# A change to a kernel

A Trainium2 kernel in raw Bass. Each change is traced through the code before it is run; then its result is given, and at the end why.

## The inputs

From the reference program:

~~~python
D_MODEL = 1024
BATCH = 1
SEQ = 256
DEPTH = 2
N_A = DEPTH // 2
N_B = DEPTH - N_A
D_FF = 2816
LRU_WIDTH = D_MODEL
LRU_BLOCKS = 4
LRU_BW = LRU_WIDTH // LRU_BLOCKS
CONV_W = 4
LRU_C = 8.0
N_HEADS = 16
HEAD_DIM = 64
D_ATTN = N_HEADS * HEAD_DIM
Q_BLOCK = 128
EPS = 1e-6
GRID_W = 64
CTX_LEN = 256
FOUR_GROUPS = 4
FOUR_GC = D_MODEL // 8
FOUR_WIDTH = FOUR_GROUPS * FOUR_GC
NA_HEADS = 8
NA_HEAD_DIM = D_MODEL // 16
NA_WIDTH = NA_HEADS * NA_HEAD_DIM
NA_WIN_ROWS = 8
NA_WIN_COLS = 16
POOL_SIZES = (2, 4, 8, 16)
POOL_GC = D_MODEL // len(POOL_SIZES)
MLP_HIDDEN = 4 * D_MODEL
N_MOD = 6
RMS_EPS = 1e-6
N_EVEN = (DEPTH + 1) // 2
N_ODD = DEPTH // 2
_drawn_inputs = setup_inputs
def setup_inputs(seed=0):
    out = dict(first_inputs(seed))
    for name, value in second_inputs(seed + 1).items():
        if name != "x":
            out[name + "_2"] = value
    return out
def setup_inputs(seed=0):
    import zlib
    import numpy as np
    out = dict(_drawn_inputs(seed))
    spreads = {}
    factors = {'ffn1_norm': 8.0,
     'mix_norm': 4.568,
     'a_b_r': 8.0,
     'a_b_i': 8.0,
     'kv_norm': 5.112,
     'k_norm': 8.0,
     'q_norm': 8.0,
     'ffn2_norm': 8.0,
     'norm1_g_2': 7.466,
     'norm2_g_2': 14.7,
     'q_norm_g_2': 24.853,
     'k_norm_g_2': 8.0,
     'rpb_2': 64.0,
     'pool_scale_2': 28.168}
    for name, (base, spread) in spreads.items():
        noise = np.random.default_rng([zlib.crc32(name.encode()), seed]).standard_normal(out[name].shape)
        drawn = base * np.exp(spread * noise) if base else spread * noise
        out[name] = __import__('jax').numpy.asarray(drawn.astype(out[name].dtype))
    for name, factor in factors.items():
        out[name] = (out[name] * factor).astype(out[name].dtype)
    return out
~~~

## The kernel

This version passes the check below. Parts that the changes do not touch are left out, as marked.

~~~python
from contextlib import ExitStack
import numpy as np
from concourse import bass, mybir
F32 = mybir.dt.float32
F32R = mybir.dt.float32r
ALU = mybir.AluOpType
ACT = mybir.ActivationFunctionType
AX_X = mybir.AxisListType.X
P = 128
D = 1024
T = 256
NC = D // P
FF = 2816
FFS = FF // P
MLP = 4096
MLS = MLP // P // 2
CONV = 4
HD = 64
EPS = 1e-6
NMOD = 6
BIG = -1e30
UNIT = 1024
RING = 8
AHEAD = 5
FFU = 4 * FFS + 2
MODG = 6
PHASES = [("ffn0", FFU), ("rec", 8), ("gate", 8), ("r", 2), ("i", 2), ("wout", 8), ("ffn1", FFU),
          ("k", 8), ("v", 8), ("ffn2", FFU), ("q", 8), ("wo", 8), ("ffn3", FFU),
          ("fq2", 8), ("k2", 4), ("v2", 4), ("four", 2), ("woe", 8), ("mlp0", 4 * MLS),
          ("pool", 2), ("mlp1", 4 * MLS)]
AT = {}
_n = 0
for _name, _count in PHASES:
    AT[_name] = _n
    _n += _count
UNITS = _n
assert UNITS % RING == 0
SMALL = ["ffn1_0", "ffn1_1", "mix_0", "mix_1", "kv", "ffn2_0", "ffn2_1", "n1_0", "n1_1", "n2_0", "n2_1",
         "cw0", "cw1", "cw2", "cw3", "cb", "br", "bi", "lam", "pscale"]
COL = {n: NC * i for i, n in enumerate(SMALL)}
# ... lines 41 to 44 left out
NSMALL = COL["kg"] + 4
CC = {"ident": 0, "ones": 128, "tri": 256, "headsum": 384, "stick": 512, "colmask": 896, "headbc": 960}
NCONST = CC["headbc"] + NC * P
NLATE = 1024 + 2 * P
STICK = T + P
TABW = 4 * 6 * HD
TY = {n: NC * i for i, n in enumerate(["cond", "cond2", "negabs", "e", "den", "q", "q2", "poly", "sp8", "nsp8", "relu",
                                       "G1", "Gc", "G2", "H1", "H2", "Gp", "na"])}
OPS = {n: i for i, n in enumerate("ffn0 mix0 y ffn1 kv ffn2 mix1 att ffn3 even mixed mlp0 pooled mlp1".split())}
ACC = {n: i for i, n in enumerate("ffn0 rec gate r i wout ffn1 k v ffn2 q wo ffn3 fq2 k2 v2 woe mlp0 pool mlp1".split())}
RD = {n: i for i, n in enumerate("ffn0 rec gate wout ffn1 k v ffn2 q wo ffn3 fq2 k2 v2 woe mlp0 pool mlp1".split())}
NORMS = "start ffn0 wout ffn1 ctx ffn2 wo ffn3 woe mlp0 pool".split()
NRM = {n: i for i, n in enumerate(NORMS)}
HN = {"k": 0, "q": 1, "q2": 2, "k2": 3}
HNP = {"k": 0, "q": 4, "q2": 8, "k2": 10}
HEAD_BANK = {"k": 0, "q": 4, "q2": 4, "k2": 5}
STEPS = {"ffn0": 0, "ffn1": FFS, "ffn2": 2 * FFS, "ffn3": 3 * FFS, "mlp0": 4 * FFS, "mlp1": 4 * FFS + MLS}
class Signals:
    def __init__(self, sem):
        self.params_in = sem("params_in")
        self.consts_in = sem("consts_in")
        self.x_in = sem("x_in")
        self.ctx_in = sem("ctx_in")
        self.late_in = sem("late_in")
# ... lines 69 to 155 left out
def build(nc, stream, x_in, ctx_in, small, consts, late, cnt, tab, out):
    with ExitStack() as es:
        def sb(name, cols, dt=F32):
            return es.enter_context(nc.sbuf_tensor(name, [P, cols], dt))
        raw = sb("raw", RING * UNIT)
        w_hi = sb("w_hi", RING * UNIT, F32R)
        w_lo = sb("w_lo", RING * UNIT, F32R)
        x_t = sb("x", NC * T)
        u_hi_t = sb("u_hi", NC * 2 * T, F32R)
        u_lo_t = sb("u_lo", NC * 2 * T, F32R)
# ... lines 166 to 176 left out
        psum = es.enter_context(nc.psum_tensor("psum", [P, 8, 512], F32))
        x = x_t[:, :].rearrange("p (k t) -> p k t", k=NC)
        u_hi = u_hi_t[:, :].rearrange("p (k t) -> p k t", k=NC)
        u_lo = u_lo_t[:, :].rearrange("p (k t) -> p k t", k=NC)
# ... lines 181 to 198 left out
        def ck(t, k=NC):
            return t[:, :].rearrange("p (k t) -> p k t", k=k)
        def col(name, k=0, n=1):
            return prm[:, COL[name] + k:COL[name] + k + n]
        def ty(name, k=0, n=1):
            return tiny[:, TY[name] + k:TY[name] + k + n]
        def half(b):
            return slice(b * 512, (b + 1) * 512)
        def bank2(b):
            return psum[:, b, :].rearrange("p (k t) -> p k t", k=2)
        def over2(row):
            return row.unsqueeze(1).broadcast_to([P, 2, T])
        def sem(name):
            return es.enter_context(nc.semaphore(name))
        S = Signals(sem)
        raw_landed = [sem(f"raw_landed{n}") for n in range(RING // 2)]
        tab_in = [sem(f"tab_in{n}") for n in range(2)]
        block = es.enter_context(nc.Block())
        @block.sync
        def _(sp):
            sp.dma_start(prm[:, :], small).then_inc(S.params_in, 16)
            sp.dma_start(x_t[:, :], x_in).then_inc(S.x_in, 16)
            def load(pair, src, i=0):
                slot = pair % (RING // 2)
                sp.dma_start(raw[:, 2 * slot * UNIT:2 * (slot + 1) * UNIT], src).then_inc(raw_landed[slot], 16)
            for pair in range(RING // 2):
                load(pair, stream[pair])
                if pair == 0:
                    sp.dma_start(cst[:, :], consts).then_inc(S.consts_in, 16)
            with sp.Fori(1, UNITS // RING) as i:
                for slot in range(RING // 2):
                    sp.wait_ge(S.lo_ready, RING * i + 2 * slot + 2 - RING)
                    load(slot, stream[i * (RING // 2) + slot])
            sp.wait_ge(S.out_done, 4 * 16)
        @block.gpsimd
        def _(pool):
            gp = nc.gpsimd
            def sum_squares(n):
                for b in range(1, 4):
                    pool.wait_ge(S.sq_ready, 4 * n + b + 1)
                    if b > 1:
                        pool.wait_ge(S.pool_sum, 3 * n + b - 1)
                    a = buf[4][:, half(0)]
                    gp.tensor_tensor(a, a, buf[4][:, half(b)], ALU.add).then_inc(S.pool_sum, 1)
                pool.wait_ge(S.pool_sum, 3 * n + 3)
                gp.tensor_tensor(buf[4][:, 0:T], buf[4][:, 0:T], buf[4][:, T:2 * T], ALU.add).then_inc(S.ssq_ready, 1)
            for n, name in enumerate(NORMS):
                if name == "ctx":
                    pool.dma_start(buf[3][:, :], ctx_in).then_inc(S.ctx_in, 16)
                if name == "woe":
                    pool.wait_ge(S.acc_ready, 4 * ACC["ffn3"] + 4)
                    pool.dma_start(buf5[:, 0:NLATE], late).then_inc(S.late_in, 16)
                    pool.wait_ge(S.v2_turned, 4)
                    pool.dma_start(buf[2][:, 0:TABW], tab[0]).then_inc(tab_in[0], 16)
                    pool.wait_ge(S.mixed_lo, 4)
                    pool.dma_start(buf[4][:, 0:TABW], tab[1]).then_inc(tab_in[1], 16)
                    pool.wait_ge(S.normed, HNP["k2"] + 4)
                    pool.dma_start(cst[:, CC["headbc"]:CC["headbc"] + 4 * T], cnt).then_inc(S.cnt_in, 16)
                sum_squares(n)
        @block.scalar
        def _(act):
            sc = nc.scalar
            nxt = [0]
            def split_hi(c, i=0):
                slot = c % RING
                act.wait_ge(raw_landed[slot // 2], 16 * (c // RING + 1 + i))
                if c >= RING or not isinstance(i, int):
                    act.wait_ge(S.unit_used, RING * i + c - RING + 2)
                u = slice(slot * UNIT, (slot + 1) * UNIT)
                sc.activation(w_hi[:, u], raw[:, u], ACT.Copy).then_inc(S.hi_ready, 1)
            def pump_to(last):
                while nxt[0] <= min(last, UNITS - 1):
                    split_hi(nxt[0])
                    nxt[0] += 1
            def x_updated(name, b):
                if name == "start":
                    act.wait_ge(S.x_in, 16)
                    act.wait_ge(S.params_in, 16)
                else:
                    act.wait_ge(S.acc_read, 4 * RD[name] + b + 1)
            def square(n, src, b):
                if b == 0 and n:
                    act.wait_ge(S.ms_psum, n)
                sc.activation(buf[4][:, half(b)], src[:, half(b)], ACT.Square).then_inc(S.sq_ready, 1)
            def root(n):
                act.wait_ge(S.ms_ready, n + 1)
                sc.activation(root_t[:, 0:T], ms[:, 0:T], ACT.Sqrt).then_inc(S.root_ready, 1)
            def gain_operand(gain, name, norm=True):
                for b in range(4):
                    x_updated(name, b)
                    for k in (2 * b, 2 * b + 1):
                        sc.activation(u_hi[:, k, 0:T], x[:, k, :], ACT.Identity, scale=col(gain, k))\
                          .then_inc(S.operand_hi, 1)
                    if norm:
                        square(NRM[name], x_t, b)
                if norm:
                    root(NRM[name])
            def norm_only(name):
                for b in range(4):
                    x_updated(name, b)
                    square(NRM[name], x_t, b)
                root(NRM[name])
            def buffer_operand(src, ready, base=0):
                for b in range(4):
                    act.wait_ge(ready, base + b + 1)
                    sc.activation(u_hi[:, 2 * b:2 * b + 2, 0:T], ck(src)[:, 2 * b:2 * b + 2, :], ACT.Copy)\
                      .then_inc(S.operand_hi, 2)
            def swiglu(name):
                c0, h0, g0 = AT[name], STEPS[name], MODG * int(name[3])
                assert nxt[0] == c0 + AHEAD
                def copy_rows(g):
                    act.wait_ge(S.mod_rows, g + 1)
                    if not isinstance(g, int) or g:
                        act.wait_ge(S.mod_turned, g)
                    sc.activation(mod_rows, psum[0:4, 6, :], ACT.Copy).then_inc(S.mod_copied, 1)
                def hidden(j, par, c, i=0, n_units=4):
                    act.wait_ge(S.up_scaled, h0 + j + 1)
                    sc.activation(sil, t2[:, 0:T], ACT.Silu).then_inc(S.gated, 1)
                    split_hi(c, i)
                    if n_units > 1:
                        split_hi(c + 1, i)
                    act.wait_ge(S.hid_f32, h0 + j + 1)
                    sc.activation(hid_hi[:, par, 0:T], h32[:, 0:T], ACT.Copy).then_inc(S.hid_hi_ready, 1)
                    for n in range(2, n_units):
                        split_hi(c + n, i)
                for n in range(5):
                    split_hi(c0 + n + AHEAD)
                with act.Fori(0, (FFS - 2) // 4) as i:
                    for s in range(4):
                        hidden(4 * i + s, s % 2, c0 + 5 + 4 * s + AHEAD, 2 * i)
                        if s == 1:
                            copy_rows(g0 + i)
                hidden(FFS - 2, 0, c0 + FFU - 5 + AHEAD)
                hidden(FFS - 1, 1, c0 + FFU - 1 + AHEAD, n_units=1)
                copy_rows(g0 + MODG - 1)
                nxt[0] = c0 + FFU + AHEAD
            def sqrelu(name):
                c0, h0 = AT[name], STEPS[name]
                assert nxt[0] == c0 + AHEAD
                def hidden(j, par):
                    act.wait_ge(S.hid_f32, h0 + j + 1)
                    sc.activation(hid_hi[:, par, :], h32, ACT.Copy).then_inc(S.hid_hi_ready, 1)
                pump_to(c0 + 1 + AHEAD)
                with act.Fori(0, (MLS - 2) // 2) as i:
                    for s in range(2):
                        c = c0 + 2 + 4 * s + AHEAD
                        split_hi(c, i)
                        split_hi(c + 1, i)
                        hidden(2 * i + s, s)
                        split_hi(c + 2, i)
                        split_hi(c + 3, i)
                nxt[0] = c0 + 4 * MLS - 6 + AHEAD
                pump_to(c0 + 4 * MLS - 5 + AHEAD)
                hidden(MLS - 2, 0)
                pump_to(c0 + 4 * MLS - 3 + AHEAD)
                hidden(MLS - 1, 1)
                pump_to(c0 + 4 * MLS - 1 + AHEAD)
            def head_norm(name, t, pieces, w):
                for b in range(pieces):
                    act.wait_ge(S.acc_read, 4 * RD["fq2" if name == "q2" else name] + b + 1 + (2 if name == "q2" else 0))
                    sc.activation(buf[4][:, half(b)], t[:, half(b)], ACT.Square).then_inc(S.head_sq, 1)
            def head_root(name, w):
                act.wait_ge(S.head_ms, HN[name] + 1)
                sc.activation(root_t[0:16, 0:w], ms[0:16, 0:w], ACT.Sqrt).then_inc(S.head_root, 1)
            act.wait_ge(S.params_in, 16)
            sc.activation(ty("cond", n=16), col("cond", n=16), ACT.Silu).then_inc(S.cond_silu, 1)
            act.wait_ge(S.cond_silu, 1)
            sc.activation(cond[:, :, 0:2], ty("cond", n=16).rearrange("p (k c) -> p k c", c=2), ACT.Copy).then_inc(S.cond_hi_ready, 1)
            act.wait_ge(S.lam_abs, 1)
            sc.activation(ty("e", n=NC), ty("negabs", n=NC), ACT.Exp).then_inc(S.lam_exp, 1)
            for b in range(4):
                x_updated("start", b)
                for k in (2 * b, 2 * b + 1):
                    sc.activation(u_hi[:, k, 0:T], x[:, k, :], ACT.Identity, scale=col("ffn1_0", k))\
                      .then_inc(S.operand_hi, 1)
                square(0, x_t, b)
                pump_to(b)
            root(0)
            pump_to(AHEAD - 1)
            swiglu("ffn0")
            gain_operand("mix_0", "ffn0")
            pump_to(AT["rec"] + 7 + 3)
            xc = ck(buf[0])
            for b in range(4):
                act.wait_ge(S.acc_read, 4 * RD["rec"] + b + 1)
                for k in (2 * b, 2 * b + 1):
                    sc.activation(xc[:, k, :], pad[:, k, 0:T], ACT.Identity, bias=col("cb", k), scale=col("cw0", k))\
                      .then_inc(S.conv_first, 1)
            pump_to(AT["gate"] + 7)
            for b in range(4):
                act.wait_ge(S.conv_tap, NC * (CONV - 2) + 2 * b + 2)
                sc.activation(u_hi[:, 2 * b:2 * b + 2, T:2 * T], xc[:, 2 * b:2 * b + 2, :], ACT.Copy)\
                  .then_inc(S.xc_hi, 1)
            pump_to(AT["i"] + 1)
# ... lines 393 to 423 left out
            act.wait_ge(S.acc_ready, 4 * ACC["v"] + 4)
            gain_operand("ffn1_1", "ffn1", norm=False)
            act.wait_ge(S.ctx_in, 16)
            act.wait_ge(S.head_sum, HN["k"] + 1)
# ... lines 428 to 444 left out
            def decay_terms(g):
                act.wait_ge(S.z_masked, g + 1)
                if g:
                    act.wait_ge(S.cum_ready, g)
                sc.activation(sp_t[:, 0:n_att], zs[g % 2][:, 0:n_att], ACT.Abs).then_inc(S.z_abs, 1)
                act.wait_ge(S.z_abs, g + 1)
                sc.activation(sp_t[:, 0:n_att], sp_t[:, 0:n_att], ACT.Exp, scale=-1.0).then_inc(S.e_ready, 1)
                act.wait_ge(S.e_ready, g + 1)
                sc.activation(sp_t[:, 0:n_att], sp_t[:, 0:n_att], ACT.Ln, bias=1.0).then_inc(S.l_ready, 1)
# ... lines 454 to 493 left out
            def na_exp(n):
                act.wait_ge(S.na_max, n + 1)
                e = buf5[:, (n % 2) * 512:(n % 2) * 512 + 512]
                sc.activation(e, e, ACT.Exp, bias=ty("na", 4 * (n % 2) + 1), accum_out=ty("na", 4 * (n % 2) + 2))\
                  .then_inc(S.na_e, 1)
            def na_turn(n):
                h, qt = n // 2, n % 2
                act.wait_ge(S.na_t, n + 1)
                if h >= 2:
                    act.wait_ge(S.na_o, h - 1)
                dst = pt[h % 2].rearrange("p (k q) -> p k q", k=4)[:, :, qt * P:(qt + 1) * P]
                sc.activation(dst, psum[:, 2 + qt, :].rearrange("p (k q) -> p k q", k=4), ACT.Copy)\
                  .then_inc(S.na_tout, 1)
            def na_hi(m):
                act.wait_ge(S.na_o, 2 * m + 2)
                sc.activation(u_hi[:, 4 + m, 0:T], psum[:, 4 + m % 2, 0:T], ACT.Copy).then_inc(S.operand_hi, 1)
# ... lines 510 to 531 left out
            for b in range(4):
                act.wait_ge(S.acc_read, 4 * RD["mlp1"] + b + 1)
                act.dma_start(out[:, half(b)], x_t[:, half(b)]).then_inc(S.out_done, 16)
        @block.vector
        def _(dve):
# ... lines 537 to 539 left out
            def link(ins):
                chain[0] += 1
                ins.then_inc(S.dve_chain, 1)
                dve.wait_ge(S.dve_chain, chain[0])
            def split_lo(c, i=0):
                dve.wait_ge(S.hi_ready, RING * i + c + 1)
                u = slice((c % RING) * UNIT, (c % RING + 1) * UNIT)
                ve.tensor_tensor(w_lo[:, u], raw[:, u], w_hi[:, u].bitcast(F32), ALU.subtract).then_inc(S.lo_ready, 1)
            def pump_to(last):
                while nxt[0] <= min(last, UNITS - 1):
                    split_lo(nxt[0])
                    nxt[0] += 1
            def acc_ready(name, b):
                dve.wait_ge(S.acc_ready, 4 * ACC[name] + b + 1)
            def inverse_root(m, r, y):
                link(ve.reciprocal(y, r))
                link(ve.scalar_tensor_tensor(r, y, -0.5, m, ALU.mult, ALU.mult))
                link(ve.tensor_tensor(r, r, y, ALU.mult))
                return ve.scalar_tensor_tensor(y, r, 1.5, y, ALU.add, ALU.mult)
            def rms(name):
                n = NRM[name]
                dve.wait_ge(S.ms_psum, n + 1)
                ve.tensor_scalar(ms[:, 0:T], psum[:, 7, 0:T], 1.0 / D, EPS, ALU.mult, ALU.add).then_inc(S.ms_ready, 1)
                dve.wait_ge(S.root_ready, n + 1)
                link(inverse_root(ms[:, 0:T], root_t[:, 0:T], rstd[:, :]))
            def update_x(name, coef=None):
                for b in range(4):
                    acc_ready(name, b)
                    if coef is None or isinstance(coef, float):
                        ins = ve.scalar_tensor_tensor(x_t[:, half(b)], psum[:, b, :], coef or 1.0, x_t[:, half(b)],
                                                      ALU.mult, ALU.add)
                    else:
                        for k in (2 * b, 2 * b + 1):
                            ins = ve.scalar_tensor_tensor(x[:, k, :], bank2(b)[:, k % 2, :], coef(k), x[:, k, :],
                                                          ALU.mult, ALU.add)
                    ins.then_inc(S.acc_read, 1)
            def gain_operand_lo(op, gain, first=0):
                for k in range(first, NC):
                    dve.wait_ge(S.operand_hi, NC * OPS[op] + k + 1)
                    ve.scalar_tensor_tensor(u_lo[:, k, 0:T], x[:, k, :], col(gain, k), u_hif[:, k, 0:T],
                                            ALU.mult, ALU.subtract).then_inc(S.operand_ready, 1)
            def update_and_operand(name, op, gain, coef):
                for b in range(5):
                    if b < 4:
                        acc_ready(name, b)
                        ve.scalar_tensor_tensor(x_t[:, half(b)], psum[:, b, :], coef, x_t[:, half(b)],
                                                ALU.mult, ALU.add).then_inc(S.acc_read, 1)
                    if b:
# ... lines 588 to 591 left out
            def buffer_operand_lo(op, src):
                for b in range(4):
                    dve.wait_ge(S.operand_hi, NC * OPS[op] + 2 * b + 2)
                    ve.tensor_tensor(u_lo[:, 2 * b:2 * b + 2, 0:T], ck(src)[:, 2 * b:2 * b + 2, :],
                                     u_hif[:, 2 * b:2 * b + 2, 0:T], ALU.subtract).then_inc(S.operand_ready, 2)
            def full_norm(src, dst, gain, shift, done):
                for b in range(4):
                    link(ve.tensor_tensor(ck(dst)[:, 2 * b:2 * b + 2, :], src[:, 2 * b:2 * b + 2, :],
                                          over2(rstd[:, :]), ALU.mult))
                    for k in (2 * b, 2 * b + 1):
                        ins = ve.tensor_scalar(ck(dst)[:, k, :], ck(dst)[:, k, :], gain(k), shift(k),
                                               ALU.mult, ALU.add)
                    ins.then_inc(done, 1)
            def swiglu(name):
                c0, h0, g0 = AT[name], STEPS[name], MODG * int(name[3])
                l, j0 = int(name[3]) // 2, 4 * MODG * (int(name[3]) % 2)
                assert nxt[0] == c0 + AHEAD, (name, nxt[0], c0)
                def hidden(j, par, c, i=0, n_units=4):
                    dve.wait_ge(S.up_ready, h0 + j + 1)
                    ve.tensor_tensor(t2.rearrange("p (k t) -> p k t", k=2), bank2(4 + par), over2(rstd[:, :]),
                                     ALU.mult).then_inc(S.up_scaled, 1)
                    split_lo(c, i)
                    dve.wait_ge(S.gated, h0 + j + 1)
                    ve.tensor_tensor(h32[:, 0:T], sil, t2[:, T:2 * T], ALU.mult).then_inc(S.hid_f32, 1)
                    if n_units > 1:
                        split_lo(c + 1, i)
                    dve.wait_ge(S.hid_hi_ready, h0 + j + 1)
                    ve.tensor_tensor(hid_lo[:, par, 0:T], h32[:, 0:T], hid_hif[:, par, 0:T], ALU.subtract)\
                      .then_inc(S.hid_ready, 1)
                    for n in range(2, n_units):
                        split_lo(c + n, i)
                for n in range(5):
                    split_lo(c0 + n + AHEAD)
                with dve.Fori(0, (FFS - 2) // 4) as i:
                    for s in range(4):
                        hidden(4 * i + s, s % 2, c0 + 5 + 4 * s + AHEAD, 2 * i)
                        if s == 2:
                            modulation(l, j0 + 4 * i, g0 + i)
                hidden(FFS - 2, 0, c0 + FFU - 5 + AHEAD)
                hidden(FFS - 1, 1, c0 + FFU - 1 + AHEAD, n_units=1)
                modulation(l, j0 + 4 * MODG - 4, g0 + MODG - 1)
                nxt[0] = c0 + FFU + AHEAD
            def modulation(l, j, g):
                dve.wait_ge(S.mod_turned, g + 1)
                where = bass.ds(j, 4) if not isinstance(j, int) else slice(j, j + 4)
                ve.tensor_reduce(mod[:, l, where, :], psum[:, 7, 0:16].rearrange("p (m t c) -> p m c t", m=4, t=2),
                                 AX_X, ALU.add).then_inc(S.mod_read, 1)
            def modulation_bias(l):
                dve.wait_ge(S.mod_read, 2 * MODG * (l + 1))
                bias = prm[:, COL["bmod"] + 48 * l:COL["bmod"] + 48 * (l + 1)].unsqueeze(2).broadcast_to([P, 48, 2])
                link(ve.tensor_tensor(mod[:, l, :, :], mod[:, l, :, :], bias, ALU.add))
            def part(l, n, k=None, c=0):
                if k is None:
                    return mod[:, l, NC * n:NC * (n + 1), c]
                return mod[:, l, NC * n + k, c:c + 1]
            def scale_gain(dst, l, n, gain, c=0):
                link(ve.scalar_tensor_tensor(ty(dst, n=NC), part(l, n, c=c), 1.0, col(gain, n=NC), ALU.add, ALU.mult))
            def sqrelu(name):
                c0, h0 = AT[name], STEPS[name]
                assert nxt[0] == c0 + AHEAD
                def hidden(j, par, c, i=0):
                    dve.wait_ge(S.up_ready, h0 + j + 1)
                    ve.tensor_scalar(t2, psum[:, 4 + par, :], 0.0, None, ALU.max).then_inc(S.up_scaled, 1)
                    dve.wait_ge(S.up_scaled, h0 + j + 1)
                    ve.tensor_tensor(h32, t2, t2, ALU.mult).then_inc(S.hid_f32, 1)
                    split(c, i)
                    split(c + 1, i)
                    dve.wait_ge(S.hid_hi_ready, h0 + j + 1)
                    ve.tensor_tensor(hid_lo[:, par, :], h32, hid_hif[:, par, :], ALU.subtract).then_inc(S.hid_ready, 1)
                    split(c + 2, i)
                    split(c + 3, i)
                last = min(c0 + 4 * MLS + AHEAD, UNITS)
                def split(c, i):
                    if not isinstance(i, int) or c < last:
                        split_lo(c, i)
                pump_to(c0 + 1 + AHEAD)
                with dve.Fori(0, (MLS - 2) // 2) as i:
                    for s in range(2):
                        hidden(2 * i + s, s, c0 + 2 + 4 * s + AHEAD, i)
                hidden(MLS - 2, 0, c0 + 4 * MLS - 6 + AHEAD)
                hidden(MLS - 1, 1, c0 + 4 * MLS - 2 + AHEAD)
                nxt[0] = last
            def head_norm(name, t, chunks, w, gain, b0):
                n = HN[name]
                dve.wait_ge(S.head_sum, n + 1)
                ve.tensor_scalar(ms[0:16, 0:w], psum[0:16, HEAD_BANK[name], 0:w], 1.0 / HD, EPS, ALU.mult, ALU.add)\
                  .then_inc(S.head_ms, 1)
                dve.wait_ge(S.head_root, n + 1)
                inverse_root(ms[0:16, 0:w], root_t[0:16, 0:w], head_rs[0:16, 0:w]).then_inc(S.head_rs, 1)
                for b in range(chunks * w // 512):
                    dve.wait_ge(S.head_bc, HNP[name] + b + 1)
                    ve.scalar_tensor_tensor(t[:, half(b)], t[:, half(b)], col(gain), psum[:, b0 + b, :],
                                            ALU.mult, ALU.mult).then_inc(S.normed, 1)
            dve.wait_ge(S.cond_hi_ready, 1)
            ve.tensor_tensor(cond[:, :, 2:4], ty("cond", n=16).rearrange("p (k c) -> p k c", c=2), condf[:, :, 0:2],
                             ALU.subtract)\
              .then_inc(S.cond_ready, 1)
            link(ve.tensor_scalar(ty("relu", n=NC), col("lam", n=NC), -1.0, 0.0, ALU.mult, ALU.max))
            link(ve.tensor_scalar(ty("q", n=NC), col("lam", n=NC), 0.0, None, ALU.max))
            link(ve.tensor_tensor(ty("negabs", n=NC), ty("relu", n=NC), ty("q", n=NC), ALU.add))
            ve.tensor_scalar(ty("negabs", n=NC), ty("negabs", n=NC), -1.0, None, ALU.mult).then_inc(S.lam_abs, 1)
            pump_to(0)
            gain_operand_lo("ffn0", "ffn1_0")
            pump_to(3)
            rms("start")
            pump_to(AHEAD - 1)
            dve.wait_ge(S.lam_exp, 1)
            e, den, q, q2, poly = (ty(n, n=NC) for n in ("e", "den", "q", "q2", "poly"))
            link(ve.tensor_scalar(den, e, 2.0, None, ALU.add))
            link(ve.reciprocal(den, den))
            link(ve.tensor_tensor(q, e, den, ALU.mult))
            link(ve.tensor_tensor(q2, q, q, ALU.mult))
            link(ve.tensor_scalar(poly, q2, 1.0 / 15, None, ALU.mult))
            for m in (13, 11, 9, 7, 5, 3):
                link(ve.scalar_tensor_tensor(poly, poly, 1.0 / m, q2, ALU.add, ALU.mult))
            link(ve.scalar_tensor_tensor(poly, poly, 1.0, q, ALU.add, ALU.mult))
            link(ve.scalar_tensor_tensor(poly, poly, 2.0, ty("relu", n=NC), ALU.mult, ALU.add))
            ve.tensor_scalar(ty("sp8", n=NC), poly, 8.0, None, ALU.mult).then_inc(S.lam_ready, 1)
            ve.tensor_scalar(ty("nsp8", n=NC), poly, -8.0, None, ALU.mult).then_inc(S.lam_ready, 1)
            swiglu("ffn0")
            update_and_operand("ffn0", "mix0", "mix_0", 0.5)
# ... lines 713 to 721 left out
            for tap in range(1, CONV):
                for k in range(NC):
                    if tap == 1:
                        dve.wait_ge(S.conv_first, k + 1)
                    else:
                        dve.wait_ge(S.conv_tap, NC * (tap - 2) + k + 1)
                    ve.scalar_tensor_tensor(xc[:, k, :], pad[:, k, tap:tap + T], col(f"cw{tap}", k), xc[:, k, :],
# ... lines 729 to 814 left out
            def heads4(t):
                return t[:, 0:n_att].rearrange("p (h c) -> p h c", h=4)
            def mask_scores(g):
                dve.wait_ge(S.z_ready, g + 1)
                if g >= 2:
                    dve.wait_ge(S.o_ready, g - 1)
                if g == 0:
                    dve.wait_ge(S.consts_in, 16)
                ve.scalar_tensor_tensor(heads4(zs[g % 2]), psum[:, 0:4, 0:STICK], HD ** -0.5,
                                        stick.unsqueeze(1).broadcast_to([P, 4, STICK]), ALU.mult, ALU.add)\
                  .then_inc(S.z_masked, 1)
            def softplus(g):
                dve.wait_ge(S.l_ready, g + 1)
                ve.scalar_tensor_tensor(sp_t[:, 0:n_att], zs[g % 2][:, 0:n_att], 0.0, sp_t[:, 0:n_att],
                                        ALU.max, ALU.add).then_inc(S.sp_ready, 1)
# ... lines 830 to 892 left out
            def na_scores(n):
# ... lines 894 to 907 left out
                link(ve.tensor_reduce(ty("na", a), s, AX_X, ALU.max))
                ve.tensor_scalar(ty("na", a + 1), ty("na", a), -1.0, None, ALU.mult).then_inc(S.na_max, 1)
            def na_normalise(n):
                s = buf5[:, (n % 2) * 512:(n % 2) * 512 + 512]
                a = 4 * (n % 2)
                dve.wait_ge(S.na_e, n + 1)
                link(ve.reciprocal(ty("na", a + 3), ty("na", a + 2)))
                ve.tensor_scalar(s, s, ty("na", a + 3), None, ALU.mult).then_inc(S.na_p, 1)
            def na_lo(m):
                dve.wait_ge(S.operand_hi, NC * OPS["mixed"] + 4 + m + 1)
                ve.tensor_tensor(u_lo[:, 4 + m, 0:T], psum[:, 4 + m % 2, 0:T], u_hif[:, 4 + m, 0:T],
                                 ALU.subtract).then_inc(S.operand_ready, 1)
# ... lines 920 to 935 left out
            W = T + 16
            def pieces(g):
                return [buf[g][:, n * 2 * W:(n + 1) * 2 * W].rearrange("p (k t) -> p k t", k=2) for n in range(3)]
# ... lines 939 to 977 left out
        def _(pe):
            te = nc.tensor
            def unit_ready(c, i=0):
                pe.wait_ge(S.lo_ready, RING * i + c + 1)
            def operand(name, k):
                pe.wait_ge(S.operand_ready, NC * OPS[name] + k + 1)
            def read(name, b):
                pe.wait_ge(S.acc_read, 4 * RD[name] + b + 1)
            def norm_sum(name):
                n = NRM[name]
                pe.wait_ge(S.ssq_ready, n + 1)
                if n == 0:
                    pe.wait_ge(S.consts_in, 16)
                te.matmul(psum[:, 7, 0:T], ones, buf[4][:, 0:T], start=True, stop=True).then_inc(S.ms_psum, 1)
            def product(dst, c, at, hi, lo, first, last):
                w = slice((c % RING) * UNIT + at, (c % RING) * UNIT + at + P)
                ins = te.matmul(dst, w_hi[:, w], hi, start=first, stop=False, skip_group_check=True)
                if begun[0] != c:
                    ins.then_inc(S.unit_used, 1)
                    begun[0] = c
                te.matmul(dst, w_hi[:, w], lo, start=False, stop=False, skip_group_check=True)
                return te.matmul(dst, w_lo[:, w], hi, start=False, stop=last, skip_group_check=True)
            begun = [-1]
            def all_k(c, i, dst, op=None):
                unit_ready(c, i)
                for k in range(NC):
                    if op:
                        operand(op, k)
                    ins = product(dst, c, k * P, u_hi[:, k, 0:T], u_lo[:, k, 0:T], k == 0, k == NC - 1)
                return ins
            def one_k(c, i, hi, lo, b0, first, last, free=None):
                unit_ready(c, i)
                for n in range(NC):
                    if free and n % 2 == 0:
                        free(n // 2)
                    ins = product(bank2(b0 + n // 2)[:, n % 2, :], c, n * P, hi, lo, first and n % 2 == 0, last)
                    if last and n % 2:
                        ins.then_inc(S.acc_ready, 1)
            def project(name, op, b0, free=None, hooks={}):
                for k in range(NC):
                    operand(op, k)
                    one_k(AT[name] + k, 0, u_hi[:, k, 0:T], u_lo[:, k, 0:T], b0, k == 0, k == NC - 1,
                          free if k == 0 else None)
                    if k in hooks:
                        hooks[k]()
            def block_diagonal(name, b0, t0, ready):
                for n in range(4):
# ... lines 1025 to 1033 left out
                    ins.then_inc(S.acc_ready, 1)
            def modulate(c, i, q, g):
                unit_ready(c, i)
                if q == 0 and not (isinstance(g, int) and g == 0):
                    pe.wait_ge(S.mod_copied, g)
                if q == 0 and not isinstance(g, int):
                    pe.wait_ge(S.mod_read, g - 1)
                for kk in range(2):
                    at = slice((c % RING) * UNIT + kk * 512, (c % RING) * UNIT + (kk + 1) * 512)
                    k = 2 * q + kk
                    ins = te.matmul(psum[0:4, 6, :], cond[:, k, :], w_hi[:, at], start=k == 0, stop=False,
                                    skip_group_check=True)
                    if kk == 0:
                        ins.then_inc(S.unit_used, 1)
                    ins = te.matmul(psum[0:4, 6, :], cond[:, k, :], w_lo[:, at], start=False, stop=k == NC - 1,
                                    skip_group_check=True)
                if q == 3:
                    ins.then_inc(S.mod_rows, 1)
            def turn_modulation():
                for m in range(4):
                    ins = te.transpose(psum[:, 7, 4 * m:4 * m + 4], mod_rows[:, m * P:(m + 1) * P], ident[0:4, 0:4])
                ins.then_inc(S.mod_turned, 1)
            def up(c, i, j, par, h0, op=None):
                if not isinstance(j, int) or j >= 2:
                    pe.wait_ge(S.up_scaled, h0 + j - 1)
                all_k(c, i, bank2(4 + par)[:, 0, :], op)
                all_k(c + 1, i, bank2(4 + par)[:, 1, :]).then_inc(S.up_ready, 1)
            def swiglu(name, norm):
                c0, h0, g0 = AT[name], STEPS[name], MODG * int(name[3])
                def down(j, par, c, i=0, first=False, last=False):
                    pe.wait_ge(S.hid_ready, h0 + j + 1)
                    one_k(c, i, hid_hi[:, par, 0:T], hid_lo[:, par, 0:T], 0, first, last)
                if g0 == 0:
                    pe.wait_ge(S.cond_ready, 1)
                for q in range(2):
                    modulate(c0 + q, 0, q, g0)
                up(c0 + 2, 0, 0, 0, h0, name)
                norm_sum(norm)
                modulate(c0 + 4, 0, 2, g0)
                up(c0 + 5, 0, 1, 1, h0)
                modulate(c0 + 7, 0, 3, g0)
                pe.wait_ge(S.ms_ready, NRM[norm] + 1)
                down(0, 0, c0 + 8, first=True)
                with pe.Fori(0, (FFS - 2) // 4) as i:
                    for s in range(4):
                        j, c = 2 + 4 * i + s, c0 + 9 + 4 * s
                        up(c, 2 * i, j, s % 2, h0)
                        modulate(c + 2, 2 * i, s, g0 + i + 1)
                        if s == 0:
                            turn_modulation()
                        down(j - 1, 1 - s % 2, c + 3, 2 * i)
                pe.wait_ge(S.mod_copied, g0 + MODG)
                pe.wait_ge(S.mod_read, g0 + MODG - 1)
                turn_modulation()
                down(FFS - 1, 1, c0 + FFU - 1, last=True)
            def sqrelu(name):
                c0, h0 = AT[name], STEPS[name]
                def down(j, par, c, i=0, first=False, last=False):
                    pe.wait_ge(S.hid_ready, h0 + j + 1)
                    for n in range(2):
                        one_k(c + n, i, hid_hi[:, par, n * T:(n + 1) * T], hid_lo[:, par, n * T:(n + 1) * T], 0,
                              first and n == 0, last and n == 1)
                up(c0, 0, 0, 0, h0, name)
                up(c0 + 2, 0, 1, 1, h0)
                down(0, 0, c0 + 4, first=True)
                with pe.Fori(0, (MLS - 2) // 2) as i:
                    for s in range(2):
                        j, c = 2 + 2 * i + s, c0 + 6 + 4 * s
                        up(c, i, j, s, h0)
                        down(j - 1, 1 - s, c + 2, i)
                down(MLS - 1, 1, c0 + 4 * MLS - 2, last=True)
            def head_sums(name, sq, chunks, w, free):
                b = HEAD_BANK[name]
                free()
                for m in range(chunks):
                    pe.wait_ge(S.head_sq, HNP[name] + (m * w) // 512 + 1)
                    ins = te.matmul(psum[0:16, b, 0:w], headsum[:, m, :], sq[:, m * w:(m + 1) * w],
                                    start=m == 0, stop=m == chunks - 1)
                ins.then_inc(S.head_sum, 1)
            def head_spread(name, chunks, w, b0, free=lambda b: None):
                pe.wait_ge(S.head_rs, HN[name] + 1)
                per = 512 // w
                for m in range(chunks):
                    b = b0 + m // per
                    if m % per == 0:
                        free(m // per)
                    ins = te.matmul(psum[:, b, (m % per) * w:(m % per + 1) * w], headbc[:, m, :], head_rs[0:16, 0:w],
                                    start=m % per == 0, stop=True, skip_group_check=True)
                    if m % per == per - 1:
                        ins.then_inc(S.head_bc, 1)
# ... lines 1124 to 1127 left out
            def xc_ready(n):
                pe.wait_ge(S.xc_lo, n + 1)
            def r_free(n):
                xc_ready(n)
                read("rec", n)
            def i_free(n):
                xc_ready(n)
                read("gate", n)
# ... lines 1136 to 1140 left out
            def kv_norm():
                pe.wait_ge(S.mod_read, 2 * MODG)
                norm_sum("ffn1")
            def k_sums():
                head_sums("k", buf[4], NC, T, lambda: read("k", 0))
            def k_spread():
                head_spread("k", NC, T, 0, lambda b: read("k", b))
# ... lines 1148 to 1246 left out
            def token_dft(g):
# ... lines 1248 to 1250 left out
                if g < 2:
                    pe.wait_ge(S.head_ms, HN["q2"] + 1 + g)
                else:
                    pe.wait_ge(S.dft1_out, g - 1)
                for qt in range(2):
# ... lines 1256 to 1260 left out
            for g in range(4):
# ... lines 1262 to 1265 left out
                if g:
                    pe.wait_ge(S.mixed_lo, g)
                te.matmul(psum[:, 6, 0:T], dftc[:, 0:P], ab[:, 0:T], start=True, stop=False)
                te.matmul(psum[:, 6, 0:T], dftc[:, P:2 * P], ab[:, T:2 * T], start=False, stop=True)\
                  .then_inc(S.dft2, 1)
                pe.wait_ge(S.mixed_lo, g + 1)
# ... lines 1272 to 1274 left out
                unit_ready(c)
                product(psum[:, 7, 0:T], c, (g % 2) * P, hid_hi[:, g % 2, 0:T], hid_lo[:, g % 2, 0:T], True, True)\
                  .then_inc(S.dft3, 1)
            q2, k2 = ck(buf[0])[:, 4:8, :], ck(buf[1], 4)
            vt = ck(buf[3], 4)
            pt = [buf[0][:, 0:1024], buf5[:, 1024:2048]]
            def na_scores(n):
                h, qt = n // 2, n % 2
                m, p0 = h // 2, HD * (h % 2)
                if n == 0:
                    pe.wait_ge(S.normed, HNP["k2"] + 4)
                if n >= 2:
                    pe.wait_ge(S.na_s, n - 1)
                te.matmul(psum[:, n % 2, :], q2[p0:p0 + HD, m, qt * P:(qt + 1) * P], k2[p0:p0 + HD, m, :],
                          start=True, stop=True).then_inc(S.na_z, 1)
            def na_turn(n):
                qt = n % 2
                p = buf5[:, (n % 2) * 512:(n % 2) * 512 + 512]
                pe.wait_ge(S.na_p, n + 1)
                if n >= 2:
                    pe.wait_ge(S.na_tout, n - 1)
                for kt in range(4):
                    ins = te.transpose(psum[:, 2 + qt, kt * P:(kt + 1) * P], p[:, kt * P:(kt + 1) * P], ident)
                ins.then_inc(S.na_t, 1)
# ... lines 1299 to 1323 left out
def weight_stream(w):
    units = np.zeros((UNITS, P, UNIT), np.float32)
    def k_in(m):
        return m.reshape(-1, P, D)
    def n_out(m):
        return m.reshape(NC, P, -1, P).transpose(2, 1, 0, 3).reshape(-1, P, D)
    def blocks(m):
        return m.reshape(2, 2, 2, P, 2, P).transpose(0, 3, 1, 2, 4, 5).reshape(2, P, UNIT)
    def halves(m):
        return m.reshape(4, 2, P, 512).transpose(0, 2, 1, 3).reshape(4, P, UNIT)
    mods = w["w_mod_2"].reshape(2, 4, 2, P, 12, 512).transpose(0, 4, 1, 3, 2, 5).reshape(-1, P, UNIT)
    for f, (w13, w2) in enumerate([("ffn1_w13", "ffn1_w2"), ("ffn2_w13", "ffn2_w2")] * 2):
        l, c0 = f // 2, AT[f"ffn{f}"]
        u13, u2 = n_out(w[w13][l]), k_in(w[w2][l])
        m0 = 4 * MODG * f
        units[c0:c0 + 2] = mods[m0:m0 + 2]
        for j in range(FFS):
            c = c0 + 2 + 4 * j - (j > 0)
            units[c], units[c + 1], units[c + 2] = u13[j], u13[FFS + j], mods[m0 + 2 + j]
            if j:
                units[c + 3] = u2[j - 1]
        units[c0 + FFU - 1] = u2[FFS - 1]
    for m, name in enumerate(["mlp0", "mlp1"]):
        c0 = AT[name]
        u1, u2 = n_out(w["w_mlp1_2"][m]), k_in(w["w_mlp2_2"][m])
        for j in range(MLS):
            c = c0 + 4 * j - 2 * (j > 0)
            units[c:c + 2] = u1[2 * j:2 * j + 2]
            if j:
                units[c + 2:c + 4] = u2[2 * j - 2:2 * j]
        units[c0 + 4 * MLS - 2:c0 + 4 * MLS] = u2[2 * MLS - 2:]
    a_in, w_even, w_kv = w["a_w_in"][0], w["w_in_even_2"][0], w["w_kv"]
    whole = {"gate": a_in[:, :D], "rec": a_in[:, D:], "wout": w["a_w_out"][0], "k": w_kv[:, :D], "v": w_kv[:, D:],
             "q": w["b_w_q"][0], "wo": w["b_w_o"][0], "fq2": w_even[:, :D], "woe": w["w_out_even_2"][0]}
    for name, m in whole.items():
        units[AT[name]:AT[name] + 8] = k_in(m)
    for name, m in {"r": w["a_w_r"][0], "i": w["a_w_i"][0], "pool": w["w_pool_2"][0]}.items():
        units[AT[name]:AT[name] + 2] = blocks(m)
    units[AT["k2"]:AT["k2"] + 4] = halves(w_even[:, D:D + 512])
    units[AT["v2"]:AT["v2"] + 4] = halves(w_even[:, D + 512:])
    four = w["w_four_2"][0].transpose(1, 0, 2).reshape(P, 4 * P)
    units[AT["four"], :, :2 * P], units[AT["four"] + 1, :, :2 * P] = four[:, :2 * P], four[:, 2 * P:]
    return units.reshape(UNITS // 2, 2, P, UNIT).transpose(0, 2, 1, 3).reshape(UNITS // 2, P, 2 * UNIT)
def by_feature(v):
    return v.reshape(NC, P).T
# ... lines 1369 to 1384 left out
def shape_constants():
# ... lines 1386 to 1388 left out
    cst[:, CC["ones"]:CC["ones"] + P] = 1.0
    cst[:, CC["tri"]:CC["tri"] + P] = p[:, None] >= p[None, :]
    for m in range(NC):
        for half in range(2):
            h = 2 * m + half
            cst[HD * half:HD * (half + 1), CC["headsum"] + 16 * m + h] = 1.0
            cst[h, CC["headbc"] + P * m + HD * half:CC["headbc"] + P * m + HD * (half + 1)] = 1.0
    diagonal = np.where(p[:, None] < p[None, :], 0.0, BIG)
    cst[:, CC["stick"]:CC["stick"] + P] = diagonal
    cst[:, CC["stick"] + T:CC["stick"] + STICK] = diagonal
    c = np.arange(64)
    start = np.clip(c - 8, 0, 48)
    window = (c[None, :] >= start[:, None]) & (c[None, :] < start[:, None] + 16)
    cst[:, CC["colmask"]:CC["colmask"] + HD] = np.tile(np.where(window, 0.0, BIG), (2, 1))
    late = np.zeros((P, NLATE), np.float32)
# ... lines 1404 to 1414 left out
def bias_windows(rpb):
    wide = np.zeros((8, 15, 3 * 64), np.float32)
    wide[:, :, 64:64 + 31] = rpb
    tab = np.zeros((2, P, 4, 6, 64), np.float32)
    for c in range(64):
        at = 64 + 15 - c
        rows = wide[:, :, at:at + 64]
        tab[:, c] = rows[:, 5:11].reshape(2, 4, 6, 64)
        tab[:, 64 + c] = rows[:, 4:10].reshape(2, 4, 6, 64)
    return tab.reshape(2, P, TABW)
def kernel(**inputs):
# ... lines 1426 to 1428 left out
    def tokens(v):
        return np.ascontiguousarray(v.reshape(T, NC, P).transpose(2, 1, 0).reshape(P, NC * T))
    cst, late, cnt = shape_constants()
    arrays = {"stream": weight_stream(w), "x_in": tokens(w["x"][0]), "ctx_in": tokens(w["ctx_2"][0]),
              "small": small_params(w), "consts": cst, "late": late, "cnt": cnt, "tab": bias_windows(w["rpb_2"][0])}
    nc = bacc.Bacc("TRN2", target_bir_lowering=False, num_devices=1)
    args = {}
    for name, a in arrays.items():
        arrays[name] = np.ascontiguousarray(a)
        args[name] = nc.dram_tensor(name, a.shape, mybir.dt.from_np(a.dtype), kind="ExternalInput").ap()
    out = nc.dram_tensor("out", (P, NC * T), F32, kind="ExternalOutput").ap()
# ... lines 1440 to 1443 left out
~~~

## The check

Each version is built for the chip and then run in the instruction-level simulator with its race detector on. The run must end, and the outputs must be finite and agree with the reference within bounds. A version can fail by a data race, a semaphore race, a deadlock, NaN or inf, wrong values, a read of memory that it has not written, or a refusal by the build. The simulator fills memory that was never written with NaN and refuses most reads of bytes that still belong to an earlier tile.

## Change 1, to the kernel above

~~~diff
--- before.py
+++ after.py
@@ -21,7 +21,7 @@
 BIG = -1e30
 UNIT = 1024
 RING = 8
-AHEAD = 5
+AHEAD = 6
 FFU = 4 * FFS + 2
 MODG = 6
 PHASES = [("ffn0", FFU), ("rec", 8), ("gate", 8), ("r", 2), ("i", 2), ("wout", 8), ("ffn1", FFU),
@@ -217,13 +217,14 @@
         @block.sync
         def _(sp):
             sp.dma_start(prm[:, :], small).then_inc(S.params_in, 16)
-            sp.dma_start(x_t[:, :], x_in).then_inc(S.x_in, 16)
             def load(pair, src, i=0):
                 slot = pair % (RING // 2)
                 sp.dma_start(raw[:, 2 * slot * UNIT:2 * (slot + 1) * UNIT], src).then_inc(raw_landed[slot], 16)
             for pair in range(RING // 2):
                 load(pair, stream[pair])
                 if pair == 0:
+                    sp.dma_start(x_t[:, :], x_in).then_inc(S.x_in, 16)
+                if pair == 2:
                     sp.dma_start(cst[:, :], consts).then_inc(S.consts_in, 16)
             with sp.Fori(1, UNITS // RING) as i:
                 for slot in range(RING // 2):
@@ -311,7 +312,7 @@
                     if not isinstance(g, int) or g:
                         act.wait_ge(S.mod_turned, g)
                     sc.activation(mod_rows, psum[0:4, 6, :], ACT.Copy).then_inc(S.mod_copied, 1)
-                def hidden(j, par, c, i=0, n_units=4):
+                def hidden(j, par, c, i=0, n_units=4, rows=None):
                     act.wait_ge(S.up_scaled, h0 + j + 1)
                     sc.activation(sil, t2[:, 0:T], ACT.Silu).then_inc(S.gated, 1)
                     split_hi(c, i)
@@ -319,15 +320,15 @@
                         split_hi(c + 1, i)
                     act.wait_ge(S.hid_f32, h0 + j + 1)
                     sc.activation(hid_hi[:, par, 0:T], h32[:, 0:T], ACT.Copy).then_inc(S.hid_hi_ready, 1)
+                    if rows is not None:
+                        copy_rows(rows)
                     for n in range(2, n_units):
                         split_hi(c + n, i)
                 for n in range(5):
                     split_hi(c0 + n + AHEAD)
                 with act.Fori(0, (FFS - 2) // 4) as i:
                     for s in range(4):
-                        hidden(4 * i + s, s % 2, c0 + 5 + 4 * s + AHEAD, 2 * i)
-                        if s == 1:
-                            copy_rows(g0 + i)
+                        hidden(4 * i + s, s % 2, c0 + 5 + 4 * s + AHEAD, 2 * i, rows=g0 + i if s == 1 else None)
                 hidden(FFS - 2, 0, c0 + FFU - 5 + AHEAD)
                 hidden(FFS - 1, 1, c0 + FFU - 1 + AHEAD, n_units=1)
                 copy_rows(g0 + MODG - 1)
@@ -366,15 +367,15 @@
             sc.activation(cond[:, :, 0:2], ty("cond", n=16).rearrange("p (k c) -> p k c", c=2), ACT.Copy).then_inc(S.cond_hi_ready, 1)
             act.wait_ge(S.lam_abs, 1)
             sc.activation(ty("e", n=NC), ty("negabs", n=NC), ACT.Exp).then_inc(S.lam_exp, 1)
+            pump_to(1)
             for b in range(4):
                 x_updated("start", b)
                 for k in (2 * b, 2 * b + 1):
                     sc.activation(u_hi[:, k, 0:T], x[:, k, :], ACT.Identity, scale=col("ffn1_0", k))\
                       .then_inc(S.operand_hi, 1)
                 square(0, x_t, b)
-                pump_to(b)
+            pump_to(AHEAD - 1)
             root(0)
-            pump_to(AHEAD - 1)
             swiglu("ffn0")
             gain_operand("mix_0", "ffn0")
             pump_to(AT["rec"] + 7 + 3)
@@ -649,17 +650,18 @@
             def sqrelu(name):
                 c0, h0 = AT[name], STEPS[name]
                 assert nxt[0] == c0 + AHEAD
-                def hidden(j, par, c, i=0):
+                def hidden(j, par, c, i=0, last_step=False):
                     dve.wait_ge(S.up_ready, h0 + j + 1)
                     ve.tensor_scalar(t2, psum[:, 4 + par, :], 0.0, None, ALU.max).then_inc(S.up_scaled, 1)
                     dve.wait_ge(S.up_scaled, h0 + j + 1)
                     ve.tensor_tensor(h32, t2, t2, ALU.mult).then_inc(S.hid_f32, 1)
-                    split(c, i)
-                    split(c + 1, i)
+                    if not last_step:
+                        split(c, i)
+                        split(c + 1, i)
                     dve.wait_ge(S.hid_hi_ready, h0 + j + 1)
                     ve.tensor_tensor(hid_lo[:, par, :], h32, hid_hif[:, par, :], ALU.subtract).then_inc(S.hid_ready, 1)
-                    split(c + 2, i)
-                    split(c + 3, i)
+                    for n in range(0 if last_step else 2, 4):
+                        split(c + n, i)
                 last = min(c0 + 4 * MLS + AHEAD, UNITS)
                 def split(c, i):
                     if not isinstance(i, int) or c < last:
@@ -669,7 +671,7 @@
                     for s in range(2):
                         hidden(2 * i + s, s, c0 + 2 + 4 * s + AHEAD, i)
                 hidden(MLS - 2, 0, c0 + 4 * MLS - 6 + AHEAD)
-                hidden(MLS - 1, 1, c0 + 4 * MLS - 2 + AHEAD)
+                hidden(MLS - 1, 1, c0 + 4 * MLS - 2 + AHEAD, last_step=True)
                 nxt[0] = last
             def head_norm(name, t, chunks, w, gain, b0):
                 n = HN[name]
@@ -690,11 +692,10 @@
             link(ve.tensor_scalar(ty("q", n=NC), col("lam", n=NC), 0.0, None, ALU.max))
             link(ve.tensor_tensor(ty("negabs", n=NC), ty("relu", n=NC), ty("q", n=NC), ALU.add))
             ve.tensor_scalar(ty("negabs", n=NC), ty("negabs", n=NC), -1.0, None, ALU.mult).then_inc(S.lam_abs, 1)
-            pump_to(0)
+            pump_to(1)
             gain_operand_lo("ffn0", "ffn1_0")
-            pump_to(3)
+            pump_to(AHEAD - 1)
             rms("start")
-            pump_to(AHEAD - 1)
             dve.wait_ge(S.lam_exp, 1)
             e, den, q, q2, poly = (ty(n, n=NC) for n in ("e", "den", "q", "q2", "poly"))
             link(ve.tensor_scalar(den, e, 2.0, None, ALU.add))
@@ -1065,13 +1066,11 @@
                     one_k(c, i, hid_hi[:, par, 0:T], hid_lo[:, par, 0:T], 0, first, last)
                 if g0 == 0:
                     pe.wait_ge(S.cond_ready, 1)
-                for q in range(2):
+                for q in range(4):
                     modulate(c0 + q, 0, q, g0)
-                up(c0 + 2, 0, 0, 0, h0, name)
+                up(c0 + 4, 0, 0, 0, h0, name)
                 norm_sum(norm)
-                modulate(c0 + 4, 0, 2, g0)
-                up(c0 + 5, 0, 1, 1, h0)
-                modulate(c0 + 7, 0, 3, g0)
+                up(c0 + 6, 0, 1, 1, h0)
                 pe.wait_ge(S.ms_ready, NRM[norm] + 1)
                 down(0, 0, c0 + 8, first=True)
                 with pe.Fori(0, (FFS - 2) // 4) as i:
@@ -1336,12 +1335,14 @@
         l, c0 = f // 2, AT[f"ffn{f}"]
         u13, u2 = n_out(w[w13][l]), k_in(w[w2][l])
         m0 = 4 * MODG * f
-        units[c0:c0 + 2] = mods[m0:m0 + 2]
+        units[c0:c0 + 4] = mods[m0:m0 + 4]
         for j in range(FFS):
-            c = c0 + 2 + 4 * j - (j > 0)
-            units[c], units[c + 1], units[c + 2] = u13[j], u13[FFS + j], mods[m0 + 2 + j]
+            c = c0 + 4 + 2 * j if j < 2 else c0 + 4 * j + 1
+            units[c], units[c + 1] = u13[j], u13[FFS + j]
+            if j > 1:
+                units[c + 2] = mods[m0 + 2 + j]
             if j:
-                units[c + 3] = u2[j - 1]
+                units[c + (2 if j == 1 else 3)] = u2[j - 1]
         units[c0 + FFU - 1] = u2[FFS - 1]
     for m, name in enumerate(["mlp0", "mlp1"]):
         c0 = AT[name]
~~~

### Trace

1. The diff, hunk by hunk.
- `AHEAD` goes from 5 to 6: how far ACT and DVE split weight units (`w_hi`, `w_lo`, ring of 8) ahead of PE.
- Sync queue: `x_in` moves behind raw pair 0, `consts` behind pair 2.
- ACT swiglu: `copy_rows` (PSUM bank 6 to `mod_rows`) moves inside `hidden`, behind the `hid_hi` copy and before the last two splits.
- ACT start: `pump_to(1)` before the operands, `pump_to(AHEAD - 1)` before `root(0)`.
- DVE sqrelu: the last step does all its splits after `hid_lo`.
- DVE start: `pump_to(1)`, then `pump_to(AHEAD - 1)` before `rms`.
- PE swiglu: four `modulate` calls first, then `up` at c0+4 and c0+6.
- `weight_stream`: the units of each ffn are reordered.

2. Does the stream match PE's new order? FFS = 22 and FFU = 90. Units 0..3 hold mods 0..3. For j=0, c=4 gives up units 4 and 5. For j=1, c=6 gives 6 and 7, with `u2[0]` at 8. For j=2, c=9 gives 9 and 10, mods 4 at 11, `u2[1]` at 12. For j=21, c=85 gives 85 and 86, mods 23 at 87, `u2[20]` at 88; `u2[21]` sits at 89. PE reads up(0) at 4, up(1) at 6, down(0) at 8, then `c0 + 9 + 4 * s`, with the mod at c+2 and the down at c+3. Every unit is written once and read under the same meaning.

3. Start-up order. DVE's `rms("start")` waits on `ms_psum`, which PE raises in `norm_sum` after up(0) on units 4 and 5. DVE has already done `pump_to(AHEAD - 1)`, units 0..5, and all eight operand chunks. ACT has units 0..5 and all four squares before `root(0)`. No split up to 7 has a `unit_used` wait, since `c >= RING` is false. The chain closes. With AHEAD still 5 it would have lacked unit 5.

4. Are the moved DMAs still waited for? ACT's `x_updated("start", b)` waits `x_in` before the first read. DVE reads x after `operand_hi`, which follows that wait. `norm_sum` at n == 0 waits `consts_in` before `ones`, and later PE reads of `ident` come after it on the same queue. The new early `pump_to(1)` reads raw behind `raw_landed`. Each DMA keeps its own semaphore.

5. Ring reuse. `split_hi(c)` waits `unit_used` ≥ c-6, so unit c-7 has begun. The Trainium skill's TensorE page says matmuls complete in program order, so unit c-8, the slot's last user, is done. DVE's `w_lo` write follows `hi_ready` of the same unit. AHEAD does not enter this condition, so a deeper lead can only cause waiting, not overwriting.

6. Swiglu, first trip: could a wait be circular? The opening five splits cover 6..10; unit 10 needs unit 3 begun, a `modulate` without an operand wait, whose lo is ready. For j=0, splits 11 and 12 need units 4 and 5 begun, already implied by `up_scaled`; 13 and 14 need 6 and 7, up(1), lo already split. For j=1, split 15 needs unit 8, down(0), which needs `hid_ready` of step 0, already emitted; 16 needs unit 9, up(2), which waits only for step 0's `up_scaled`.

7. Middle trips. ACT step j splits 4j+11 and 4j+12, copies `hid_hi`, then splits 4j+13 and 4j+14. These need 4j+4 (down(j-1)), 4j+5, 4j+6 (up(j+1)) and 4j+7 (the mod of step j+1). With j = 4i+1 that mod has q == 0 and waits `mod_copied` ≥ g0+i+1, which comes from this very step's `copy_rows`. Is that a cycle? The copy now stands before split 4j+14, so no. The copy waits `mod_rows` ≥ g0+i+1, raised at unit 4j+3, before down(j-1), and `mod_turned` ≥ g0+i, from the previous trip's s == 0. The mod also waits `mod_read` ≥ g0+i, raised by DVE in the previous trip at s == 2; that DVE step needed only unit 4(4i-2)+7, which comes after the turn. The order closes.

8. Last swiglu steps. j=20 splits 91..94, needing 84, 85, 86, 87; none needs a hidden value of step 20. j=21 splits 95, needing unit 88, down(20), whose `hid_ready` DVE emits in step 20 after split 92. The final `copy_rows(g0 + MODG - 1)` waits `mod_rows`, from unit 87, and `mod_turned` g0+5. No cycle.

9. Does `hid_hi[par]` get overwritten while PE reads it? Step j+2 copies after split 4j+20, which needs unit 4j+13 begun; down(j) is 4j+8. For j=21, split 95 needs unit 88, past down(19) at 84. Ordered.

10. Bank 6 is written by q=2 and q=3 earlier, but q=0 opened the group there already, and the other PE work shown in that stretch goes to banks 4, 5, 7 and 0..3. The next group's q=0 waits `mod_copied`. Bank 7: `turn_modulation` comes after the `ms_ready` wait that precedes down(0). No conflict.

11. Sqrelu with AHEAD 6, MLS = 16. ACT step j splits 4j+8 and 4j+9 before `hidden`, needing 4j+1 (down(j-1)) and 4j+2 (up(j+1)). It then splits 4j+10 and 4j+11, needing 4j+3 and 4j+4, the latter being down(j). DVE emits `hid_ready` j before its own splits of those two. The loop ends at j=13 with unit 63, so nxt = 64 agrees. Steps 14 and 15 then pump to 65, 67 and 69.

12. Last step: split 69 needs unit 62, down(15), hence `hid_ready` 15. Would DVE wait for `hi_ready` of 69 before emitting it? With `last_step=True` both early splits are skipped, so `hid_lo` comes first, then 68 and 69; 70 and 71 are stopped by `c < last`. It closes.

13. End of stream, mlp1: c0+64 = UNITS. The uncapped loop splits stop at c0+63, the last real unit, on ACT and DVE alike. After it ACT's `pump_to` and DVE's `split` do nothing. No wait for an unloaded pair.

14. Transitions between phases. Both engines assert `nxt[0] == c0 + AHEAD`. After mlp0, nxt is the pool phase's start plus 6, which is mlp1's c0+4, so c0+4 and c0+5 are pumped in the left-out stretch. Unit c0+5 needs pool unit 0 begun, hence the pooled operand. Where that pump stands relative to the operand is left out, and likewise before ffn1 to ffn3. The printed `pump_to(AT["rec"] + 7 + 3)` still lies beyond rec+6.

15. Weighing. Every printed cycle candidate closes, and the two places that the deeper lead would have locked, `copy_rows` and the last sqrelu step, are both reordered. The riskiest new access is split 4j+14 at j = 4i+1, closed by `copy_rows(rows)` before the final split loop. The remaining doubt is a deadlock in the unprinted pump placement of step 14. The forecast is a pass.

Verdict before the run: it passes the check (chance of passing: 84 in 100).

### Result

The version passed the check.

## Why change 1 passed

A near version deadlocked:

~~~text
DeadlockException: Deadlock detected!
simulate(): machine quiescent with 19 timeline(s) still parked — deadlock:
  core 0 I-1782: parked on SemWait { wait: SyncWait { sync_type: semaphore, id: 109, ant_name: Some("unit_used"), wait_mode: sem_ge_imm, wait_value: Some(509), wait_reg: None }, receive_overhead_ns: 8 }
  core 0 I-209: parked on SemWait { wait: SyncWait { sync_type: semaphore, id: 114, ant_name: Some("sq_ready"), wait_mode: sem_ge_imm, wait_value: Some(38), wait_reg: None }, receive_overhead_ns: 35 }
[cut]
~~~

From that version to this one:

~~~diff
--- before.py
+++ after.py
@@ -651,15 +651,16 @@
                 c0, h0 = AT[name], STEPS[name]
                 assert nxt[0] == c0 + AHEAD
-                def hidden(j, par, c, i=0):
+                def hidden(j, par, c, i=0, last_step=False):
                     dve.wait_ge(S.up_ready, h0 + j + 1)
                     ve.tensor_scalar(t2, psum[:, 4 + par, :], 0.0, None, ALU.max).then_inc(S.up_scaled, 1)
                     dve.wait_ge(S.up_scaled, h0 + j + 1)
                     ve.tensor_tensor(h32, t2, t2, ALU.mult).then_inc(S.hid_f32, 1)
-                    split(c, i)
-                    split(c + 1, i)
+                    if not last_step:
+                        split(c, i)
+                        split(c + 1, i)
                     dve.wait_ge(S.hid_hi_ready, h0 + j + 1)
                     ve.tensor_tensor(hid_lo[:, par, :], h32, hid_hif[:, par, :], ALU.subtract).then_inc(S.hid_ready, 1)
-                    split(c + 2, i)
-                    split(c + 3, i)
+                    for n in range(0 if last_step else 2, 4):
+                        split(c + n, i)
                 last = min(c0 + 4 * MLS + AHEAD, UNITS)
                 def split(c, i):
@@ -671,5 +672,5 @@
                         hidden(2 * i + s, s, c0 + 2 + 4 * s + AHEAD, i)
                 hidden(MLS - 2, 0, c0 + 4 * MLS - 6 + AHEAD)
-                hidden(MLS - 1, 1, c0 + 4 * MLS - 2 + AHEAD)
+                hidden(MLS - 1, 1, c0 + 4 * MLS - 2 + AHEAD, last_step=True)
                 nxt[0] = last
             def head_norm(name, t, chunks, w, gain, b0):
~~~

The easiest place to break is the end of `mlp0`, because `AHEAD = 6` moves the lead by one unit. There c0 = 446, and the last DVE step has c = c0 + 64 - 2 + 6, which is unit 514, so its splits are 514 and 515.

ACT's split of 515 waits `unit_used` ≥ 515 - 8 + 2 = 509, so unit 508 must have begun. Unit 508 is the first unit of `down(MLS - 1, 1, c0 + 4 * MLS - 2, last=True)`, which waits for `hid_ready` of step 15.

In the near version DVE ran `split(c + 1, i)`, which waits for ACT's `hi_ready` of 515, before the `hid_lo` subtraction that raises `hid_ready`. That closes a cycle of ACT, PE and DVE. The message's `wait_value: Some(509)` on `unit_used` is this ACT wait. `sq_ready` 38 = 4·9 + 1 + 1 is the Pool engine's first wait of the `mlp0` norm, likely a consequence.

Here `if not last_step:` skips both early splits, and `range(0 if last_step else 2, 4)` does them after `hid_ready`. With a lead of 5 the second early split would be 514, needing only unit 507. The rule, from the code: no split may wait, through `unit_used`, on a product that needs a value its own engine has yet to emit.

On a chip. No chip run of this version is shown, and a pass in the simulator leaves that open.

The trace in hindsight. The forecast was right. Step 12 decided it: it named split 69, unit 62 and the DVE order that would close a cycle, exactly the near version's wait of 509. Recounted: 4·13 + 11 = 63 in step 11, 4j + 14 needing 4j + 7 in step 7, and 95 needing 88 in step 8 all hold. Step 14 rested on left-out lines about the pumps between phases; the pass settles, in the simulator, that they do not deadlock. Step 15 ranked the `copy_rows` split as riskiest. Keeping that copy at its old place with the new lead is not run, so its cycle is derived from the code alone.

To carry over. When the lead of a ring of weight units grows, recompute for the last step of each phase which unit every split waits on, and check that the product starting that unit needs nothing emitted after the split on the same engine.
